# A change to a kernel

A Trainium2 kernel in raw Bass. Each change is traced through the code before it is run; then its result is given, and at the end why.

## The inputs

From the reference program:

~~~python
D_MODEL = 1024
BATCH = 1
SEQ = 1024
DEPTH = 1
MIX_WIDTH = D_MODEL
ATTN_HEAD_DIM = 64
ATTN_WIDTH = MIX_WIDTH // 2
ATTN_HEADS = ATTN_WIDTH // ATTN_HEAD_DIM
ATTN_KV_HEADS = ATTN_HEADS // 4
ATTN_KV_WIDTH = ATTN_KV_HEADS * ATTN_HEAD_DIM
WINDOW = 128
ATTN_BLOCK = 128
HGRN_KEY_DIM = 128
HGRN_WIDTH = MIX_WIDTH - ATTN_WIDTH
HGRN_HEADS = HGRN_WIDTH // HGRN_KEY_DIM
HGRN_VAL_DIM = HGRN_WIDTH // HGRN_HEADS
HGRN_KEY_WIDTH = HGRN_HEADS * HGRN_KEY_DIM
CHUNK = 64
IN_SPLITS = (ATTN_WIDTH, ATTN_KV_WIDTH, ATTN_KV_WIDTH, HGRN_KEY_WIDTH, HGRN_KEY_WIDTH, HGRN_WIDTH, HGRN_WIDTH)
IN_COLS = sum(IN_SPLITS)
IN_OFFSETS = tuple(int(s) for s in np.cumsum(IN_SPLITS)[:-1])
D_FF = ((8 * D_MODEL) // 3 + 255) // 256 * 256
CONV_WIDTH = 3
N_MOD = 6
EPS = 1e-6
POOL_WIDTH = D_MODEL // 2
POOL_WINDOWS = (2, 4, 8, 16)
N_POOL_GROUPS = len(POOL_WINDOWS)
POOL_GROUP_DIM = POOL_WIDTH // N_POOL_GROUPS
DIFF_HEAD_DIM = 64
N_DIFF_HEADS = D_MODEL // (4 * DIFF_HEAD_DIM)
def setup_inputs(seed=0):
    out = dict(first_inputs(seed))
    for name, value in second_inputs(seed + 1).items():
        if name != "x":
            out[name + "_2"] = value
    return out
def setup_inputs(seed=0):
    import zlib
    import numpy as np
    out = dict(_drawn_inputs(seed))
    spreads = {}
    factors = {'mix_norm_g': 3.098,
     'attn_sinks': 64.0,
     'attn_out_g': 9.968,
     'hgrn_lb_logits': 6.619,
     'hgrn_out_g': 5.482,
     'ffn_norm_g': 3.048,
     'conv_b': 8.0,
     'lam_q1_2': 5.934,
     'lam_k1_2': 5.034,
     'lam_q2_2': 64.0,
     'lam_k2_2': 64.0}
    for name, (base, spread) in spreads.items():
        noise = np.random.default_rng([zlib.crc32(name.encode()), seed]).standard_normal(out[name].shape)
        drawn = base * np.exp(spread * noise) if base else spread * noise
        out[name] = jnp.asarray(drawn.astype(out[name].dtype))
    for name, factor in factors.items():
        out[name] = (out[name] * factor).astype(out[name].dtype)
    return out
~~~

## The kernel

This version passes the check below. Parts that the changes do not touch are left out, as marked.

~~~python
import numpy as np
import concourse.bass as bass
from concourse import mybir
from concourse.alu_op_type import AluOpType as ALU
F32 = mybir.dt.float32
F32R = mybir.dt.float32r
U32 = mybir.dt.uint32
ACT = mybir.ActivationFunctionType
AX = mybir.AxisListType
P = 128
D = 1024
T = 1024
KD = D // P
NB = T // P
HALF = 512
FF = 2816
FT = FF // P
FG = FT // 2
EPS = 1e-6
# ... lines 20 to 22 left out
LEVELS = 7
# ... lines 24 to 29 left out
T_F, T_Q, T_I, T_G, T_QA, T_KA, T_VA = 0, 4, 8, 12, 16, 20, 21
# ... lines 31 to 33 left out
M_SHIFT, M_SCALE, M_GATE, M_SHIFT_F, M_SCALE_F, M_GATE_F = (8 * n for n in range(6))
ADA_CHUNK = 512
ADA_FIRST = 4
# ... lines 37 to 42 stand in the diff
for _name, _width in (("c", 8), ("ada_b", 48), ("mix_g", 8), ("b_in", 22), ("attn_g", 4), ("lb0", 4), ("lb1", 4),
                      ("hgrn_g", 4), ("ffn_g", 8), ("cw0", FT), ("cw1", FT), ("cw2", FT), ("cb", FT), ("final_g", 8),
                      ("pool_scale", 4), ("subln", 1), ("pre_g", 8), ("post_g", 8), ("fpre_g", 8), ("fpost_g", 8)):
# ... lines 46 to 48 left out
C_IDENT, C_AMASK, C_LMASK, C_DIST = 0, 128, 384, 384 + LEVELS * 64
# ... lines 50 to 53 left out
U_POOL = U_FFN1 + 6 * FG
# ... lines 55 to 61 left out
UNITS = U_FFN2 + 6 * FG
UPTO = {1: U_OUT, 2: U_OUT, 3: U_OUT, 4: U_FFN1, 5: U_POOL, 6: U_KV, 7: U_BR_B, 8: U_FFN2}
def build(nc, wstream, x_t, ada, cols_d, const_d, sinks_d, lams_d, pool_mix, x_spill, out, upto=99):
# ... lines 65 to 72 left out
    def small(name, n):
        nonlocal o
        t = at(name, [P, n], F32, o)
        o += -(-4 * n // 32) * 32
        return t
# ... lines 78 to 81 left out
    ones = small("ones", 1)
    eps = small("eps", 1)
    warm = small("warm", 1)
    cond = small("cond", 8)
    mod = small("mod", 48)
    gain_m = small("gain_m", 8)
    gain_f = small("gain_f", 8)
    lb = small("lb", 4)
    one_minus_lb = small("one_minus_lb", 4)
# ... lines 91 to 101 stand in the diff
    hg_part = small("hg_part", 8)
    hg_rms = small("hg_rms", 32)
    hg_rinv = small("hg_rinv", 32)
# ... lines 105 to 144 left out
    ada_acc4 = wk("ada_acc4", [P, ADA_FIRST, ADA_CHUNK], F32, 4)
    sq = [wk(f"sq{s}", [P, T], F32, 64 + 4 * s) for s in range(2)]
    sq_sum = wk("sq_sum", [P, T], F32, 0)
    sg = [wk(f"sg{s}", [P, T], F32, 4 + 4 * s) for s in range(2)]
    sg_sum = wk("sg_sum", [P, T], F32, 12)
    y_acc = wk("y_acc", [P, KD, T], F32, 4)
# ... lines 151 to 173 left out
    y2 = xk("y2", [P, KD, T], F32, 48)
    post_t = [wk(f"post_t{s}", [P, T], F32, 8 + 4 * s) for s in range(2)]
    mix_t = [wk(f"mix_t{s}", [P, T], F32, 64 + 4 * s) for s in range(2)]
    ps = [nc.alloc_psum_tensor(f"ps{s}", [P, T], F32) for s in range(4)]
    ident = const[:, C_IDENT:C_IDENT + P]
    def score_bank(n):
        return ps[(3, 0)[n // 2 % 2]][:, (n % 2) * HALF:(n % 2 + 1) * HALF]
    def col(name, n=0, w=1):
        return cols[:, COLS[name][0] + n:COLS[name][0] + n + w]
    def colv(name):
        return cols[:, COLS[name][0]:COLS[name][0] + COLS[name][1]].rearrange("p (n a) -> p n a", a=1)
    def half(t, h):
        return t[:, h * HALF:(h + 1) * HALF]
    def sem(name):
        return nc.alloc_semaphore(name)
    class Chain:
# ... lines 190 to 193 left out
        def step(self, ins):
            ins.then_inc(self.s, 1)
            self.n += 1
        def wait(self, back=0):
            self.eng.wait_ge(self.s, self.value() - back if back else self.value())
# ... lines 199 to 207 left out
    x_ready = [sem(f"x_ready{j}") for j in range(2)]
    ada_first_ready = [sem(f"ada_first_ready{j}") for j in range(ADA_FIRST)]
    cond_ready, ones_ready, eps_ready = sem("cond_ready"), sem("ones_ready"), sem("eps_ready")
# ... lines 211 to 218 stand in the diff
    f_ready, g_ready, hg_act = sem("f_ready"), sem("g_ready"), sem("hg_act")
    hg_k, hg_b, hg_d, hg_qe, hg_e, hg_qem, hg_kem, hg_p = (
        sem(n) for n in ("hg_k", "hg_b", "hg_d", "hg_qe", "hg_e", "hg_qem", "hg_kem", "hg_p"))
    hg_vs, hg_vt, hg_v, hg_kt, hg_ktok, hg_kv, hg_ss, hg_s, hg_cp, hg_dg, hg_dc, hg_o, hg_sq = (
        sem(n) for n in ("hg_vs", "hg_vt", "hg_v", "hg_kt", "hg_ktok", "hg_kv", "hg_ss", "hg_s", "hg_cp", "hg_dg",
                         "hg_dc", "hg_o", "hg_sq"))
# ... lines 225 to 227 left out
        sem(n) for n in ("at_q", "at_s", "at_m", "at_e", "at_t", "at_pt", "at_o", "at_done"))
    at_sq, at_on, at_ot = sem("at_sq"), sem("at_on"), sem("at_ot")
    mixed_hi, mixed_ready = sem("mixed_hi"), sem("mixed_ready")
    x_back = sem("x_back")
# ... lines 232 to 238 stand in the diff
    ba_full, ba_free = sem("ba_full"), sem("ba_free")
    gate_full, gate_tanh, gate_used = sem("gate_full"), sem("gate_tanh"), sem("gate_used")
    q_free, kv_free = sem("q_free"), sem("kv_free")
    vd_t, vd_ready, df_qs, df_s, df_m, df_ex, df_a, df_t, df_atr, df_pv, df_oc = (
        sem(n) for n in ("vd_t", "vd_ready", "df_qs", "df_s", "df_m", "df_ex", "df_a", "df_t", "df_atr",
                         "df_pv", "df_oc"))
# ... lines 245 to 247 left out
    o2_free, x_back2, post_scaled, post_even, post_odd, tile_sums = (
        sem(n) for n in ("o2_free", "x_back2", "post_scaled", "post_even", "post_odd", "tile_sums"))
# ... lines 250 to 279 left out
            for s in range(2):
                load_unit(2 * i + s, s)
# ... lines 282 to 290 stand in the diff
                else:
                    pool.wait_ge(added, count + k)
                    pool.tensor_tensor(total[:, :], total[:, :], src[k % 2][:, :], ALU.add).then_inc(added, 1)
        add_squares(sq, sq_sum, sq_ready, sq_added, 0)
        pool.wait_ge(ones_ready, 1)
        def split(u, s, i, first=False):
# ... lines 297 to 299 left out
            pool.tensor_tensor(w_hi[s][:, :], raw[s][:, :], ones[:, :].broadcast_to([P, 1024]),
# ... lines 301 to 309 left out
        with pool.Fori(0, HEADS) as h:
# ... lines 311 to 313 left out
            pool.tensor_tensor(d_s[0].rearrange("p (c t) -> p c t", c=NB), b3[:, :, P - 1:P].broadcast_to([P, NB, P]),
                               b3, ALU.subtract).then_inc(hg_d, 1)
            for lv in range(LEVELS - 1):
                m = P >> (lv + 1)
                dst = d_s[(lv + 1) % 2].rearrange("p (b a m) -> p b a m", a=2, m=m)
                b4 = b_c.rearrange("p (b a m) -> p b a m", a=2, m=m)
                mid = b4[:, :, 0, m - 1:m].broadcast_to([P, T // (2 * m), m])
                pool.wait_ge(hg_e, 7 * h + (lv + 1))
                pool.tensor_tensor(dst[:, :, 0, :], mid, b4[:, :, 0, :], ALU.subtract)
                pool.tensor_tensor(dst[:, :, 1, :], b4[:, :, 1, :], mid, ALU.subtract).then_inc(hg_d, 1)
# ... lines 324 to 326 left out
        for g in range(HEADS):
            o_g = xw[:, T_QA + g, :].rearrange("p (n f) -> p n f", n=NB)
            pool.tensor_tensor(o_g, o_g, at_rinv[:, :].rearrange("p (n a) -> p n a", a=1).broadcast_to([P, NB, P]),
# ... lines 330 to 342 left out
        def post_odd_tiles(m, tmp):
            for k in range(1, KD, 2):
                pool.wait_ge(post_scaled, KD * m + k + 1)
                pool.tensor_tensor(x[:, k, :], x[:, k, :], tmp[k % 2][:, :], ALU.add).then_inc(post_odd, 1)
# ... lines 347 to 350 left out
    def _(pe):
# ... lines 352 to 368 left out
        def first_pair(u0, hi, lo, ready, count, dst=(ps[0], ps[1])):
            lead = 2
            pe.wait_ge(w_split, 2 * u0 + 2)
            for n in range(KD + lead):
                for s, k in ((0, n), (1, n - lead)):
                    if not 0 <= k < KD:
                        continue
                    if s == 0:
                        pe.wait_ge(ready, count + k + 1)
                    elif k == 0:
                        pe.wait_ge(w_split, 2 * u0 + 4)
                    mm = unit_tile(dst[s], s, 1, k * P, hi, lo, first_k=k, start=(k == 0), stop=(k == KD - 1))
                    if k == KD - 1:
                        mm.then_inc(unit_done, 1)
        def unit_half(dst, s, hf, hi, lo):
            sl = slice(hf * HALF, (hf + 1) * HALF)
            for k in range(KD):
                wsl = slice(k * P, (k + 1) * P)
                pe.matmul(dst, w_hi[s][:, wsl], hi[:, k, sl], start=(k == 0), stop=False)
                pe.matmul(dst, w_hi[s][:, wsl], lo[:, k, sl], start=False, stop=False)
                mm = pe.matmul(dst, w_lo[s][:, wsl], hi[:, k, sl], start=False, stop=(k == KD - 1))
# ... lines 390 to 393 left out
        def branch(u0, hi, lo, full, free):
            with pe.Fori(0, 2) as i:
                for s in range(2):
                    pe.wait_ge(w_split, 2 * (2 * i + (u0 + s)) + 2)
# ... lines 398 to 417 stand in the diff
            return mm
        pe.wait_ge(ones_ready, 1)
        pe.wait_ge(const_ready, 16)
        norm(0)
# ... lines 422 to 428 stand in the diff
            pe.wait_ge(ada_rest_acc, j + 1)
            for n in range(4):
# ... lines 431 to 443 stand in the diff
                pe.wait_ge(w_split, 4 * n + (2 * (U_IN + ATTN_UNITS + f // 2) + 2))
            pe.wait_ge(fill_used, 4 * n + (f + 1))
            mm = unit_half(half(ps[3], 1), f // 2, f % 2, h_hi, h_lo)
            mm.then_inc(unit_done if f % 2 else fill_full, 1)
        def window(n, first=False, with_ada=False):
            kcs = (1,) if first else (0, 1)
            def turn(j):
                pe.wait_ge(at_e, 2 * n + (j + 1))
                pe.wait_ge(at_pt, 2 * n + (j + 1))
                for kc in kcs:
                    for g in range(HEADS):
                        mm = pe.transpose(ps[2][:, (kc * HEADS + g) * P:(kc * HEADS + g + 1) * P],
                                          at_p[j][:, g * 256 + kc * P:g * 256 + (kc + 1) * P], ident)
# ... lines 457 to 503 left out
        with pe.Fori(0, HEADS) as h:
# ... lines 505 to 508 left out
            for n, lv in enumerate(LEVEL_ORDER):
# ... lines 510 to 515 left out
                src = p_s[lv % 3] if lv < LEVELS - 1 else p_next
# ... lines 517 to 519 left out
                bank = score_bank(n)
# ... lines 521 to 561 left out
        gemm(KD, U_OUT, h_hi, h_lo, out_free, first=1)
        norm(1)
        if upto < 5:
            return
        def ffn_phase(f, u0, hready):
# ... lines 567 to 569 left out
            def down(i, unit):
                pe.wait_ge(f["act_ready"], 2 * i)
                for n in range(KD):
# ... lines 573 to 575 left out
                    if n >= 2:
                        pe.wait_ge(f["dn_free"], 8 * i + (n - 9))
# ... lines 578 to 582 left out
            with pe.Fori(1, FG) as i:
# ... lines 584 to 586 left out
                down(i, 6 * i + u0)
                for k in range(2):
                    pe.wait_ge(f["dn_free"], 8 * i + (k - 1))
# ... lines 590 to 602 stand in the diff
        gemm(4, U_POOL, h_hi, h_lo, pl_free, first=1)
        gemm(4, U_Q, h_hi, h_lo, q_free)
        pe.wait_ge(pl_w, 16)
        for g in range(4):
            pe.wait_ge(pl_pooled, g + 1)
            pe.wait_ge(pl_ready, g - 1) if g >= 2 else None
            for h in range(2):
                mm = pe.matmul(half(ps[2 + g % 2], h), pool_w[:, g, :], half(pool_d[:, g, :], h), start=True,
# ... lines 611 to 633 left out
        def gate_half(h, i):
# ... lines 635 to 638 left out
            mm = unit_half(half(ps[3], 1), s, hf, h_hi, h_lo)
            mm.then_inc(unit_done if hf else gate_full, 1)
        with pe.Fori(0, HEADS) as h:
            diff_scores(h, 0)
            gate_half(h, 0)
            for i in range(NB):
                pe.wait_ge(df_a, NB * h + (i + 1))
                for kc in range(i + 1):
                    mm = pe.transpose(ps[2][:, kc * P:(kc + 1) * P], df_e[0][:, kc * P:(kc + 1) * P], ident)
# ... lines 648 to 665 left out
        branch(U_BR_B, do_hi, do_lo, bb_full, bb_free)
        first_pair(U_OUT2, h_hi, h_lo, mx_ready, 0, dst=(ps[2], ps[3]))
        gemm(KD, U_OUT2, h_hi, h_lo, o2_free, first=1)
# ... lines 669 to 677 stand in the diff
        norm(6)
    @block.scalar
    def _(act):
        chain = Chain(act, act_chain)
        def root_table():
            act.wait_ge(eps_ready, 1)
            act.activation(warm[:, :], eps[:, :], ACT.Sqrt)
        def squares(n, src, ready, gain=None):
            root_table()
# ... lines 687 to 702 stand in the diff
                act.activation(h_hi[:, k, :], sq[k % 2][:, :], ACT.Identity,
                               bias=(mod[:, shift + k:shift + k + 1] if shift is not None else 0.0)).then_inc(nrm_hi, 1)
        act.dma_start(const[:, :], const_d).then_inc(const_ready, 16)
# ... lines 706 to 708 left out
        act.activation(cond[:, :], col("c", 0, 8), ACT.Silu).then_inc(cond_ready, 1)
        act.wait_ge(eps_ready, 1)
        norm(0, x, lambda k: act.wait_ge(x_ready[k // 4], 16))
        act.wait_ge(mod_first, 1)
        norm_split(0, M_SHIFT)
# ... lines 714 to 717 left out
        for s, t in enumerate((T_VA, T_KA)):
            act.wait_ge(unit_done, U_IN + s + 1)
            act.activation(xw[:, t, :], ps[s][:, :], ACT.Identity, bias=col("b_in", t)).then_inc(in_free, 1)
        with act.Fori(1, ATTN_UNITS // 2) as i:
            for s in range(2):
                act.wait_ge(unit_done, 2 * i + (U_IN + s + 1))
                act.wait_ge(cols_ready, 16)
                act.activation(xw[:, 2 * i + (T_QA + s - 2), :], ps[s][:, :], ACT.Identity,
                               bias=colv("b_in")[:, 2 * i + (T_QA + s - 2), :]).then_inc(in_free, 1)
# ... lines 727 to 729 left out
        def window(n, first=False):
            lo = P if first else 0
            def exps(j):
                act.wait_ge(at_m, 2 * n + (j + 1))
                for g in range(HEADS):
                    part = at_p[j][:, g * 256 + lo:(g + 1) * 256]
                    act.activation(part, part, ACT.Exp, bias=at_neg[:, 4 * j + g:4 * j + g + 1],
# ... lines 737 to 741 left out
            def filled(f):
# ... lines 743 to 748 left out
                act.activation(xw[:, 2 * n + s, hf * HALF:(hf + 1) * HALF], half(ps[3], 1), ACT.Identity,
                               bias=colv("b_in")[:, 2 * n + s, :]).then_inc(fill_used, 1)
# ... lines 751 to 765 left out
        for h in range(HEADS):
            act.activation(xw[:, T_F + h, :], xw[:, T_F + h, :], ACT.Identity, scale=one_minus_lb[:, h:h + 1],
                           bias=lb[:, h:h + 1]).then_inc(hg_act, 1)
# ... lines 769 to 831 left out
        act.activation(hg_rms[:, :], hg_ssq[:, :], ACT.Sqrt, bias=eps[:, :], scale=1.0 / P).then_inc(hg_root, 1)
        act.activation(at_rms[:, :], at_ssq[:, :], ACT.Sqrt, bias=eps[:, :], scale=1.0 / (4 * P)).then_inc(hg_root, 1)
        for h in range(HEADS):
# ... lines 835 to 837 left out
            act.activation(h_hi[:, 2 * h + 1, :], ps[2 + h % 2][:, :], ACT.Copy, scale=col("attn_g", h)).then_inc(mixed_hi, 1)
        if upto < 4:
            return
        norm(1, x, lambda k: act.wait_ge(out_free, 2 + k + 1))
        norm_split(1, M_SHIFT_F)
        if upto < 5:
            return
        def ffn_phase(f, conv, u0):
            def tile(i, t, tail=False):
                act.wait_ge(unit_done, u0 + 2 * t + 1 if tail else 6 * i + (u0 + 4 * t - 1))
                if conv:
                    act.wait_ge(cols_ready, 16)
                    act.activation(conv_u[:, :], ps[2 * t][:, :], ACT.Identity, scale=colv("cw2")[:, 2 * i + t, :],
                                   bias=colv("cb")[:, 2 * i + t, :]).then_inc(f["conv0"], 1)
# ... lines 852 to 860 left out
                tile(0, t, tail=True)
            with act.Fori(1, FG) as i:
# ... lines 863 to 871 stand in the diff
        act.wait_ge(fin_x, KD)
        act.dma_start(x_spill, x).then_inc(spilled, 16)
# ... lines 874 to 882 left out
        with act.Fori(0, 2) as i:
            for s in range(2):
                act.wait_ge(unit_done, 2 * i + (U_Q + s + 1))
                act.wait_ge(spilled, 16)
                act.activation(qo[:, 2 * i + s, :], ps[s][:, :], ACT.Copy, scale=DH ** -0.5).then_inc(q_free, 1)
        for g in range(4):
            act.wait_ge(pl_mixed, g + 1)
            act.activation(br_hi[:, g, :], ps[2 + g % 2][:, :], ACT.Copy, scale=col("pool_scale", g)).then_inc(pl_hi, 1)
        act.wait_ge(q_free, 2 + 4)
        act.sem_inc(ba_free, 2)
        with act.Fori(0, KD // 2) as i:
            for s in range(2):
# ... lines 895 to 899 left out
                act.activation(gated[:, 2 * i + s, :], ps[s][:, :], ACT.Copy, scale=0.5).then_inc(ba_free, 1)
# ... lines 901 to 905 left out
        for base_t, dst in ((0, df_kv[:, :, 0, :]), (4, vt)):
            with act.Fori(0, 2) as i:
                for s in range(2):
                    act.wait_ge(unit_done, 2 * i + (U_KV + base_t + s + 1))
                    act.wait_ge(pl_pooled, 4)
                    act.activation(dst[:, 2 * i + s, :], ps[s][:, :], ACT.Copy).then_inc(kv_free, 1)
# ... lines 912 to 916 left out
        with act.Fori(0, HEADS) as h:
            act.activation(df_k[:, :], df_kv[:, h, 0, :], ACT.Copy)
            act.activation(df_q[:, 0, :], qo[:, h, 0:P], ACT.Copy).then_inc(df_qs, 1)
            for i in range(NB):
                nk = (i + 1) * P
                act.wait_ge(df_m, NB * h + (i + 1))
                for c in range(2):
                    ins = act.activation(df_e[c][:, 0:nk], df_e[c][:, 0:nk], ACT.Exp, bias=df_neg[:, c:c + 1],
# ... lines 925 to 933 left out
                act.activation(gate_t[i % 2][:, :], half(ps[3], 1), ACT.Tanh, scale=0.5).then_inc(gate_tanh, 1)
# ... lines 935 to 944 left out
        act.activation(df_rms[:, :], df_ssq[:, :], ACT.Sqrt, bias=eps[:, :], scale=1.0 / P).then_inc(df_root, 1)
# ... lines 946 to 948 left out
        for h in range(HEADS):
            act.wait_ge(df_ot, h + 1)
            act.activation(do_hi[:, h, :], ps[h][:, :], ACT.Copy, scale=subln8[:, :]).then_inc(do_hi_ready, 1)
# ... lines 952 to 957 left out
        def out2_tile(k):
            act.wait_ge(unit_done, U_OUT2 + k + 1)
            act.activation(y2[:, k, :], ps[k % 2 if k >= 2 else 2 + k][:, :], ACT.Copy).then_inc(o2_free, 1)
            act.wait_ge(o2_free, 2 + k + 1)
        norm(4, y2, out2_tile)
        root_table()
        for k in range(KD):
            act.wait_ge(post_odd if k % 2 else post_even, k // 2 + 1)
# ... lines 966 to 973 stand in the diff
        ffn_phase(ffn[1], False, U_FFN2)
        norm(6, y_acc, lambda k: act.wait_ge(ffn[1]["dn_free"], 8 * (FG - 1) + k + 1))
# ... lines 976 to 980 left out
    def _(dve):
        chain = Chain(dve, dve_chain)
        def add_square(n, k):
            m = KD * SQ_RUN[n]
            dve.wait_ge(sq_ready, m + k + 1)
# ... lines 986 to 1000 stand in the diff
                    ins = dve.tensor_tensor(h_lo[:, k, :], sq[k % 2][:, :], h_hi[:, k, :].bitcast(F32), ALU.subtract)
                else:
                    ins = dve.scalar_tensor_tensor(h_lo[:, k, :], sq[k % 2][:, :], mod[:, shift + k:shift + k + 1],
                                                   h_hi[:, k, :].bitcast(F32), ALU.add, ALU.subtract)
                ins.then_inc(h_ready, 1)
            for k in range(KD):
# ... lines 1007 to 1014 stand in the diff
            w = ADA_CHUNK // 2
            for k in range(KD):
                for hh in range(2):
                    sl = slice(hh * w, (hh + 1) * w)
                    if k == 0:
                        ins = dve.tensor_scalar(dst[:, sl], src[:, k, sl], cond[:, 0:1], None, ALU.mult)
                    else:
                        chain.wait(1)
                        ins = dve.scalar_tensor_tensor(dst[:, sl], src[:, k, sl], cond[:, k:k + 1], dst[:, sl],
                                                       ALU.mult, ALU.add)
                    if inc is not None and k == KD - 1 and hh == 1:
                        ins.then_inc(inc, 1)
                    else:
                        chain.step(ins)
        dve.wait_ge(cols_ready, 16)
        dve.wait_ge(cond_ready, 1)
        for j in range(ADA_FIRST):
# ... lines 1032 to 1045 stand in the diff
                                            ALU.add, lam_s[:, 0:1]))
        dve.tensor_tensor_reduce(lams[:, 128:192], lams[:, 128:192], lams[:, 192:256], 1.0, 0.0, ALU.mult,
                                 ALU.add, lam_s[:, 1:2]).then_inc(lam_ready, 1)
        dve.wait_ge(lam_exp, 2)
        chain.step(dve.tensor_scalar(one_minus_lb[:, :], lb[:, :], -1.0, 1.0, ALU.mult, ALU.add))
        chain.step(dve.tensor_tensor(neg_lam[:, :], lam_s[:, 3:4], lam_s[:, 2:3], ALU.subtract))
        chain.step(dve.tensor_scalar(subln8[:, :], col("subln"), 1.0 - LAMBDA_INIT, None, ALU.mult))
        chain.wait()
        chain.step(dve.tensor_scalar(neg_lam[:, :], neg_lam[:, :], -LAMBDA_INIT, None, ALU.add))
        mod_v = mod[:, 16:48].rearrange("p (j n) -> p j n", n=4)
        ada_b_v = col("ada_b", 16, 32).rearrange("p (j n) -> p j n", n=4)
# ... lines 1057 to 1060 left out
        def ada_mod(j):
            dve.wait_ge(ada_rest_sum, j + 1)
            dve.tensor_tensor(mod_v[:, j, :], ps[3][:, HALF:HALF + 4], ada_b_v[:, j, :], ALU.add).then_inc(mod_rest, 1)
# ... lines 1064 to 1078 left out
        def window(n, first=False, with_ada=False, last=False):
# ... lines 1080 to 1083 left out
            for j in range(2):
# ... lines 1085 to 1088 left out
                chain.wait()
                chain.step(dve.tensor_reduce(at_max[:, hd], p_v[j][:, :, lo:], AX.X, ALU.max))
                chain.wait()
                chain.step(dve.tensor_tensor(at_max[:, hd], at_max[:, hd], sinks[:, hd], ALU.max))
                chain.wait()
# ... lines 1094 to 1102 left out
            for j in range(2):
# ... lines 1104 to 1106 left out
                chain.wait()
                chain.step(dve.reciprocal(at_rec[:, hd], at_sum[:, hd]))
                chain.wait()
# ... lines 1110 to 1137 left out
        chain.wait(1)
        chain.step(dve.memset(resets.rearrange("p (c t) -> p c t", c=NB)[:, :, 0:1], 0.0))
        chain.wait()
        dve.wait_ge(f_ready, HEADS)
        lmask = const[:, C_LMASK:C_LMASK + LEVELS * 64].bitcast(U32).rearrange("p (l t) -> p l t", l=LEVELS)
        def copy_scores(h, n):
# ... lines 1144 to 1152 left out
            dst = s_t.rearrange("p (c b a m) -> p c b a m", c=NB, a=2, m=m)[:, :, :, 1, :]
            msk = lmask[:, lv, :].rearrange("p (a b m) -> p a b m", a=1, m=m).broadcast_to([P, NB, P // (2 * m), m])
            dat = score_bank(n).rearrange("p (c b m) -> p c b m", c=NB, m=m)
            dve.copy_predicated(dst, msk, dat).then_inc(hg_cp, 1)
# ... lines 1157 to 1163 left out
        def state_step(h, c):
# ... lines 1165 to 1168 left out
            chain.wait()
            ins = dve.scalar_tensor_tensor(state[:, (c + 1) * P:(c + 2) * P], state[:, c * P:(c + 1) * P],
# ... lines 1171 to 1177 left out
        def decays(h, ahead=0):
            dve.tensor_tensor_scan(b_c, resets, xw[:, (T_LN + ahead) + h, :], 0.0, ALU.mult, ALU.add).then_inc(hg_b, 1)
        def hgrn_head(h, last=False):
            dve.tensor_scalar(k_f, xw[:, T_F + h, :], -1.0, 1.0, ALU.mult, ALU.add).then_inc(hg_k, 1)
# ... lines 1182 to 1224 left out
        dve.reciprocal(hg_rinv[:, :], hg_rms[:, :]).then_inc(hg_inv, 1)
        dve.reciprocal(at_rinv[:, :], at_rms[:, :]).then_inc(hg_inv, 1)
        dve.wait_ge(hg_inv, 1)
        dve.wait_ge(hg_sq, HEADS + 1)
        def hg_gate(h):
            dve.wait_ge(hg_ot, h + 1)
            dve.wait_ge(hg_act, 3 + HEADS)
            dve.scalar_tensor_tensor(xw[:, T_G + h, :], ps[h % 2][:, :], col("hgrn_g", h), xw[:, T_G + h, :], ALU.mult,
                                     ALU.mult).then_inc(hg_done, 1)
        def mixed_low(h):
# ... lines 1235 to 1238 left out
            dve.scalar_tensor_tensor(h_lo[:, 2 * h + 1, :], ps[2 + h % 2][:, :], col("attn_g", h),
                                     h_hi[:, 2 * h + 1, :].bitcast(F32), ALU.mult, ALU.subtract).then_inc(mixed_ready, 1)
        for h in range(HEADS):
            dve.tensor_tensor(hb[:, 12 + h, :].rearrange("p (c t) -> p c t", c=NB),
                              xw[:, T_I + h, :].rearrange("p (c t) -> p c t", c=NB),
                              hg_rinv[:, 8 * h:8 * h + 8].rearrange("p (c a) -> p c a", a=1).broadcast_to([P, NB, P]),
# ... lines 1245 to 1256 left out
        gate_m = mod[:, M_GATE:M_GATE + 8]
        gate_f = mod[:, M_GATE_F:M_GATE_F + 8]
        dve.sem_inc(out_free, 2)
        for n in range(KD):
            dve.wait_ge(unit_done, U_OUT + n + 1)
            dve.scalar_tensor_tensor(x[:, n, :], ps[n % 2][:, :], gate_m[:, n:n + 1], x[:, n, :],
                                     ALU.mult, ALU.add).then_inc(out_free, 1)
# ... lines 1264 to 1270 stand in the diff
            def product(i, t, first=False):
                u, v = ps[2 * t], ps[2 * t + 1]
                if conv:
                    dve.wait_ge(f["conv0"], 2 * i + (t + 1))
                    chain.step(dve.scalar_tensor_tensor(conv_u[:, 1:], u[:, 0:T - 1], colv("cw1")[:, 2 * i + t, :],
                                                        conv_u[:, 1:], ALU.mult, ALU.add))
                    chain.wait()
                    dve.scalar_tensor_tensor(conv_u[:, 2:], u[:, 0:T - 2], colv("cw0")[:, 2 * i + t, :],
                                             conv_u[:, 2:], ALU.mult, ALU.add).then_inc(f["conv"], 1)
# ... lines 1280 to 1288 left out
            def down(i, unit, last=False):
                for n in range(KD):
# ... lines 1291 to 1294 left out
                    residual(n, ps[2 + n % 2]).then_inc(f["dn_free"], 1)
                    if last and n:
                        add_square(last_norm, n - 1)
# ... lines 1298 to 1301 left out
            with dve.Fori(1, FG) as i:
# ... lines 1303 to 1308 left out
                chain.leave(FG - 1)
            down(FG, u0 + 6 * FG - 2, last=True)
# ... lines 1311 to 1331 stand in the diff
        if upto < 6:
            return
        dve.wait_ge(pl_free, 2 + 4)
        for g, w in enumerate(WINDOWS):
            p = pool_p[:, g, :]
            src = p
            if g:
                dve.wait_ge(pl_pooled, g)
            for r in range(g + 1):
                sh = 1 << r
                dst = pool_s[r % 2]
                chain.wait()
                dve.tensor_copy(dst[:, 0:sh], src[:, 0:sh])
                chain.step(dve.tensor_tensor(dst[:, sh:], src[:, sh:], src[:, 0:T - sh], ALU.add))
                src = dst
            chain.wait()
            edge = pool_s[(g + 1) % 2][:, 0:16]
            chain.step(dve.tensor_tensor(edge, src[:, 0:16], const[:, C_CNT + 16 * g:C_CNT + 16 * g + 16], ALU.mult))
            chain.wait()
            dve.tensor_tensor(pool_d[:, g, 0:16], edge, p[:, 0:16], ALU.subtract)
            dve.scalar_tensor_tensor(pool_d[:, g, 16:], src[:, 16:], 1.0 / w, p[:, 16:], ALU.mult,
                                     ALU.subtract).then_inc(pl_pooled, 1)
        for g in range(4):
            dve.wait_ge(pl_hi, g + 1)
            dve.scalar_tensor_tensor(br_lo[:, g, :], ps[2 + g % 2][:, :], col("pool_scale", g),
# ... lines 1357 to 1360 left out
        bias = const[:, C_DIST:C_DIST + T]
# ... lines 1362 to 1366 left out
        def diff_head(h, gate):
            for i in range(NB):
# ... lines 1369 to 1371 left out
                chain.wait()
# ... lines 1373 to 1377 left out
                chain.wait()
# ... lines 1379 to 1385 left out
                chain.wait()
                chain.step(dve.scalar_tensor_tensor(df_ratio[:, :], df_rec[:, 1:2], df_sum[:, 0:1], neg_lam[:, :],
                                                    ALU.mult, ALU.mult))
                chain.wait()
                dve.scalar_tensor_tensor(df_e[0][:, 0:nk], df_e[1][:, 0:nk], df_ratio[:, :], df_e[0][:, 0:nk],
                                         ALU.mult, ALU.add).then_inc(df_a, 1)
# ... lines 1392 to 1396 left out
        def gate_a(n, hf, t):
            sl = slice(hf * HALF, (hf + 1) * HALF)
            return dve.scalar_tensor_tensor(gated[:, n, sl], t[:, :], 1.0, gated[:, n, sl], ALU.add, ALU.mult)
        def gate_b_tile(n, hf, t):
            return dve.tensor_scalar(gate_b[:, n - KD, hf * HALF:(hf + 1) * HALF], t[:, :], 1.0, None, ALU.add)
# ... lines 1402 to 1406 left out
        for h in range(2):
            for i in range(NB):
                sl = slice(i * P, (i + 1) * P)
                ins = dve.tensor_tensor_reduce(vt[:, h, sl], qo[:, h, sl], qo[:, h, sl], 1.0, 0.0, ALU.mult, ALU.add,
# ... lines 1411 to 1413 left out
        chain.step(dve.reciprocal(df_rinv[:, :], df_rms[:, :]))
        chain.wait()
        for h in range(HEADS):
            o_h = qo[:, h, :].rearrange("p (n f) -> p n f", n=NB)
            dve.tensor_tensor(o_h, o_h, df_rinv[:, NB * h:NB * h + NB].rearrange("p (n a) -> p n a", a=1)
                              .broadcast_to([P, NB, P]), ALU.mult).then_inc(df_on, 1)
# ... lines 1420 to 1430 left out
        for n in range(KD):
# ... lines 1432 to 1435 left out
            chain.step(dve.scalar_tensor_tensor(mix_t[n % 2][:, :], ps[n % 2][:, :], 0.5, gate_b[:, n, :], ALU.mult,
                                                ALU.mult))
            chain.wait()
            dve.tensor_tensor(gated[:, n, :], gated[:, n, :], mix_t[n % 2][:, :], ALU.add).then_inc(bb_free, 1)
# ... lines 1440 to 1464 stand in the diff
        dve.wait_ge(y_zero, 1)
# ... lines 1466 to 1472 stand in the diff
    r = np.arange(P)
    t[:, C_IDENT:C_IDENT + P] = np.eye(P)
    rel = P + r[:, None] - np.arange(2 * P)[None, :]
# ... lines 1476 to 1491 left out
def branch_units(w):
    u = up_units(w)
    return u.reshape(KD // 2, 2, P, HALF).transpose(0, 2, 1, 3).reshape(KD // 2, P, D)
def ffn_units(first, second, down):
    a, b = up_units(first), up_units(second)
    d = down.reshape(FG, 2, P, 2, 4, P).transpose(0, 3, 2, 4, 1, 5).reshape(FT, P, D)
    order = [a[0], b[0], a[1], b[1]]
    for i in range(1, FG):
        order += [a[2 * i], b[2 * i], d[2 * i - 2], d[2 * i - 1], a[2 * i + 1], b[2 * i + 1]]
    return np.stack(order + [d[FT - 2], d[FT - 1]])
def kernel(**inputs):
# ... lines 1503 to 1505 left out
    heads = np.arange(D // 2).reshape(2, HEADS, DH).transpose(1, 0, 2).reshape(-1)
# ... lines 1507 to 1548 left out
~~~

## The check

Each version is built for the chip and then run in the instruction-level simulator with its race detector on. The run must end, and the outputs must be finite and agree with the reference within bounds. A version can fail by a data race, a semaphore race, a deadlock, NaN or inf, wrong values, a read of memory that it has not written, or a refusal by the build. The simulator fills memory that was never written with NaN and refuses most reads of bytes that still belong to an earlier tile.

## Change 1, to the kernel above

~~~diff
--- before.py
+++ after.py
@@ -37,6 +37,7 @@
 ADA_REST = 8
 SQ_RUN = {0: 0, 1: 1, 2: 2, 4: 3, 5: 4, 6: 5}
 ADD_RUN = {0: 0, 1: 1, 2: 2, 4: 3, 6: 4}
+NORM_BANK = {0: 3, 1: 3, 2: 2, 3: 3, 4: 2, 5: 3, 6: 0}
 ADA_BLOCKS = ADA_REST - 3
 COLS = {}
 _n = 0
@@ -91,11 +92,7 @@
     subln8 = small("subln8", 1)
     neg_lam = small("neg_lam", 1)
     lam_s = small("lam_s", 4)
-    rms = small("rms", 8)
-    rinv = small("rinv", 8)
-    ms3 = small("ms3", 8)
-    rms3 = small("rms3", 8)
-    rinv3 = small("rinv3", 8)
+    eps_sq = small("eps_sq", 1)
     gain_3 = small("gain_3", 8)
     chunk_decay = small("chunk_decay", 8)
     hg_ssq = small("hg_ssq", 32)
@@ -211,8 +208,8 @@
     ada_first_acc, ada_first_sum, mod_first = sem("ada_first_acc"), sem("ada_first_sum"), sem("mod_first")
     ada_rest_ready, ada_rest_acc, ada_rest_sum, mod_rest = (sem("ada_rest_ready"), sem("ada_rest_acc"),
                                                             sem("ada_rest_sum"), sem("mod_rest"))
-    sq_ready, sq_added, stat_ready, rms_ready, rinv_ready, rb_ready = (
-        sem("sq_ready"), sem("sq_added"), sem("stat_ready"), sem("rms_ready"), sem("rinv_ready"), sem("rb_ready"))
+    sq_ready, sq_added, stat_ready, rms_ready, rinv_ready = (
+        sem("sq_ready"), sem("sq_added"), sem("stat_ready"), sem("rms_ready"), sem("rinv_ready"))
     nrm_scaled, nrm_hi, h_ready = sem("nrm_scaled"), sem("nrm_hi"), sem("h_ready")
     in_free = sem("in_free")
     fill_full, fill_used = sem("fill_full"), sem("fill_used")
@@ -232,7 +229,7 @@
     out_free = sem("out_free")
     ffn = [{n: sem(f"ffn{b}_{n}") for n in ("conv0", "conv", "silu", "act", "hi", "act_ready", "dn_full",
                                             "dn_free")} for b in (1, 2)]
-    fin_x, fin_ms, sg_ready, sg_added = sem("fin_x"), sem("fin_ms"), sem("sg_ready"), sem("sg_added")
+    fin_x, sg_ready, sg_added = sem("fin_x"), sem("sg_ready"), sem("sg_added")
     spilled = sem("spilled")
     pl_free, pl_w, pl_pooled, pl_mixed, pl_hi, pl_ready = (
         sem(n) for n in ("pl_free", "pl_w", "pl_pooled", "pl_mixed", "pl_hi", "pl_ready"))
@@ -282,9 +279,10 @@
     @block.gpsimd
     def _(pool):
         pool.memset(ones[:, :], 1.0).then_inc(ones_ready, 1)
+        pool.memset(eps_sq[:, :], EPS * EPS)
         pool.memset(eps[:, :], EPS).then_inc(eps_ready, 1)
         def add_squares(src, total, ready, added, count):
-            for k in range(KD):
+            for k in range(KD - 1):
                 pool.wait_ge(ready, count + k + 1)
                 if k == 0:
                     pool.tensor_copy(total[:, :], src[0][:, :]).then_inc(added, 1)
@@ -398,20 +396,17 @@
                     for n in range(2):
                         pe.wait_ge(free, 4 * i + (2 * s + n + 1))
                         unit_tile(ps[n], s, 4, n * 4 * P, hi, lo).then_inc(unit_done if n else full, 1)
-        def token_sums(dst, src):
-            for j in range(NB):
-                mm = pe.matmul(dst[:, j:j + 1], src[:, j * P:(j + 1) * P], ones[:, :], start=True, stop=True)
-            return mm
-        def spread(dst, src):
-            for j in range(NB):
-                mm = pe.matmul(dst[:, j * P:(j + 1) * P], src[:, j:j + 1].broadcast_to([P, P]), ident,
-                               start=True, stop=True)
+        def spread_sums(dst, src, start, stop, factor=ones):
+            for j in range(2):
+                mm = pe.matmul(half(dst, j), factor[:, :].broadcast_to([P, P]), half(src, j), start=start, stop=stop)
+                if stop:
+                    mm.then_inc(stat_ready, 1)
             return mm
         def norm(n):
-            pe.wait_ge(sq_added, KD * (ADD_RUN[n] + 1))
-            token_sums(ps[3], sq_sum).then_inc(stat_ready, 1)
-            pe.wait_ge(rinv_ready, n + 1)
-            spread(ps[2], rinv).then_inc(rb_ready, 1)
+            pe.wait_ge(sq_added, (KD - 1) * (ADD_RUN[n] + 1))
+            spread_sums(ps[NORM_BANK[n]], sq_sum, True, False)
+            pe.wait_ge(sq_ready, KD * (SQ_RUN[n] + 1))
+            spread_sums(ps[NORM_BANK[n]], sq[1], False, True)
         def transposes(dst, src, n=NB):
             for j in range(n):
                 mm = pe.transpose(dst[:, j * P:(j + 1) * P], src[:, j * P:(j + 1) * P], ident)
@@ -422,7 +417,7 @@
         for j in range(16):
             if j % 4 == 0:
                 pe.wait_ge(ada_first_acc, j // 4 + 1)
-            mm = pe.matmul(ps[3][:, 16 + j:17 + j], ada_acc4[:, j // 4, (j % 4) * P:(j % 4 + 1) * P], ones[:, :],
+            mm = pe.matmul(ps[2][:, j:j + 1], ada_acc4[:, j // 4, (j % 4) * P:(j % 4 + 1) * P], ones[:, :],
                            start=True, stop=True)
         mm.then_inc(ada_first_sum, 1)
         def ada_chunk(j):
@@ -431,13 +426,13 @@
                 mm = pe.matmul(ps[3][:, HALF + n:HALF + n + 1], ada_rest[:, 0, n * P:(n + 1) * P], ones[:, :],
                                start=True, stop=True)
             mm.then_inc(ada_rest_sum, 1)
-        pe.wait_ge(mod_first, 1)
         first_pair(U_IN, h_hi, h_lo, h_ready, 0)
         ada_chunk(0)
         with pe.Fori(1, ATTN_UNITS // 2) as i:
             gemm_pair(i, U_IN, h_hi, h_lo, in_free)
             ada_chunk(i)
         pe.wait_ge(in_free, 2 + 1)
+        pe.wait_ge(mod_first, 1)
         transposes(ps[2], xw[:, T_VA, :]).then_inc(va_t, 1)
         def fill(n, f):
             if f % 2 == 0:
@@ -590,13 +585,16 @@
                     up(1, k, 6 * i + (u0 + 2 + k))
             down(FG, u0 + 6 * FG - 2)
         ffn_phase(ffn[0], U_FFN1, KD)
-        pe.wait_ge(sq_added, KD * (ADD_RUN[2] + 1))
-        token_sums(ps[3], sq_sum)
-        pe.wait_ge(sg_added, KD)
-        token_sums(ps[3][:, NB:], sg_sum).then_inc(stat_ready, 2)
-        pe.wait_ge(rinv_ready, 4)
-        spread(ps[2], rinv3).then_inc(rb_ready, 1)
-        spread(ps[3], rinv).then_inc(rb_ready, 1)
+        pe.wait_ge(sq_added, (KD - 1) * (ADD_RUN[2] + 1))
+        spread_sums(ps[0], sq_sum, True, False)
+        spread_sums(ps[1], sq_sum, True, False, eps)
+        pe.wait_ge(sg_added, KD - 1)
+        spread_sums(ps[1], sg_sum, False, False)
+        pe.wait_ge(sq_ready, KD * (SQ_RUN[2] + 1))
+        spread_sums(ps[1], sq[1], False, False, eps)
+        pe.wait_ge(sg_ready, KD)
+        spread_sums(ps[1], sg[1], False, True)
+        spread_sums(ps[0], sq[1], False, True)
         if upto < 6:
             return
         first_pair(U_POOL, h_hi, h_lo, h_ready, 2 * KD)
@@ -669,9 +667,9 @@
         norm(4)
         for k in range(KD):
             pe.wait_ge(sq_ready, KD * SQ_RUN[5] + k + 1)
-            token_sums(ps[3][:, NB * (k + 1):], sq[k % 2]).then_inc(tile_sums, 1)
-        pe.wait_ge(rinv_ready, 6)
-        spread(ps[2], rinv).then_inc(rb_ready, 1)
+            mm = spread_sums(ps[NORM_BANK[5]], sq[k % 2], k == 0, k == KD - 1)
+            if k < KD - 1:
+                mm.then_inc(tile_sums, 1)
         if upto < 9:
             return
         ffn_phase(ffn[1], U_FFN2, 3 * KD)
@@ -687,16 +685,20 @@
             for k in range(KD):
                 ready(k)
                 if k >= 2:
-                    act.wait_ge(sq_added, KD * ADD_RUN[n] + k - 1)
+                    act.wait_ge(sq_added, (KD - 1) * ADD_RUN[n] + k - 1)
                 act.activation(sq[k % 2][:, :], src[:, k, :], ACT.Square).then_inc(sq_ready, 1)
                 if gain is not None:
                     if k >= 2:
                         act.wait_ge(sg_added, k - 1)
                     act.activation(sg[k % 2][:, :], src[:, k, :], ACT.Square, scale=gain(k)).then_inc(sg_ready, 1)
-        def norm(n, src, ready, gain=None):
-            squares(n, src, ready, gain)
-            act.wait_ge(stat_ready, n + 1)
-            act.activation(rms[:, :], ps[3][:, 0:NB], ACT.Sqrt, bias=eps[:, :], scale=1.0 / D).then_inc(rms_ready, 1)
+        def roots(n, dst, src, bias):
+            for j in range(2):
+                act.wait_ge(stat_ready, 2 * n + j + 1)
+                act.activation(half(dst, j), half(src, j), ACT.Sqrt, bias=bias[:, :], scale=1.0 / D).then_inc(rms_ready, 1)
+        def norm(n, src, ready):
+            squares(n, src, ready)
+            bank = ps[NORM_BANK[n]]
+            roots(n, bank, bank, eps)
         def norm_split(m, shift=None):
             for k in range(KD):
                 act.wait_ge(nrm_scaled, KD * m + k + 1)
@@ -863,9 +865,9 @@
                 for t in range(2):
                     tile(i, t)
         ffn_phase(ffn[0], True, U_FFN1)
-        norm(2, x, lambda k: act.wait_ge(ffn[0]["dn_free"], 8 * (FG - 1) + k + 1), gain=lambda k: col("final_g", k))
-        act.wait_ge(fin_ms, 1)
-        act.activation(rms3[:, :], ms3[:, :], ACT.Sqrt, bias=eps[:, :], scale=1.0 / D).then_inc(rms_ready, 1)
+        squares(2, x, lambda k: act.wait_ge(ffn[0]["dn_free"], 8 * (FG - 1) + k + 1), gain=lambda k: col("final_g", k))
+        roots(2, ps[2], ps[1], eps_sq)
+        roots(3, ps[3], ps[0], eps)
         norm_split(2)
         if upto < 6:
             return
@@ -966,8 +968,7 @@
             if k >= 2:
                 act.wait_ge(tile_sums, k - 1)
             act.activation(sq[k % 2][:, :], x[:, k, :], ACT.Square).then_inc(sq_ready, 1)
-        act.wait_ge(stat_ready, 6)
-        act.activation(rms[:, :], ms3[:, :], ACT.Sqrt, bias=eps[:, :], scale=1.0 / D).then_inc(rms_ready, 1)
+        roots(5, ps[NORM_BANK[5]], ps[NORM_BANK[5]], eps)
         norm_split(3)
         if upto < 9:
             return
@@ -986,15 +987,15 @@
             if k == 0:
                 dve.tensor_copy(sq_sum[:, :], sq[0][:, :]).then_inc(sq_added, 1)
             else:
-                dve.wait_ge(sq_added, KD * ADD_RUN[n] + k)
+                dve.wait_ge(sq_added, (KD - 1) * ADD_RUN[n] + k)
                 dve.tensor_tensor(sq_sum[:, :], sq_sum[:, :], sq[k % 2][:, :], ALU.add).then_inc(sq_added, 1)
-        def norm(n, added=KD - 1):
-            for k in range(added, KD):
-                add_square(n, k)
-            dve.wait_ge(rms_ready, n + 1)
-            dve.reciprocal(rinv[:, :], rms[:, :]).then_inc(rinv_ready, 1)
-            dve.wait_ge(rb_ready, n + 1)
-        def norm_split(m, src, gain, shift=None):
+        def norm(n):
+            bank = ps[NORM_BANK[n]]
+            for j in range(2):
+                dve.wait_ge(rms_ready, 2 * n + j + 1)
+                dve.reciprocal(half(bank, j), half(bank, j)).then_inc(rinv_ready, 1)
+            dve.wait_ge(rinv_ready, 2 * n + 2)
+        def norm_split(m, n, src, gain, shift=None):
             def low(k):
                 dve.wait_ge(nrm_hi, KD * m + k + 1)
                 if shift is None:
@@ -1007,8 +1008,8 @@
                 if k >= 2:
                     low(k - 2)
                     dve.wait_ge(h_ready, KD * m + k - 1)
-                dve.scalar_tensor_tensor(sq[k % 2][:, :], src[:, k, :], gain(k), ps[2][:, :], ALU.mult,
-                                         ALU.mult).then_inc(nrm_scaled, 1)
+                dve.scalar_tensor_tensor(sq[k % 2][:, :], src[:, k, :], gain(k), ps[NORM_BANK[n]][:, :],
+                                         ALU.mult, ALU.mult).then_inc(nrm_scaled, 1)
             low(KD - 2)
             low(KD - 1)
         def ada_sum(dst, src, inc=None):
@@ -1032,14 +1033,14 @@
             dve.wait_ge(ada_first_ready[j], 16)
             ada_sum(ada_acc4[:, j, :], ada_first[:, j, :, :], ada_first_acc)
             if j == ADA_FIRST - 2:
-                norm(0, added=KD)
+                norm(0)
         dve.wait_ge(ada_first_sum, 1)
-        chain.step(dve.tensor_tensor(mod[:, 0:16], ps[3][:, 16:32], col("ada_b", 0, 16), ALU.add))
+        chain.step(dve.tensor_tensor(mod[:, 0:16], ps[2][:, 0:16], col("ada_b", 0, 16), ALU.add))
         chain.wait()
         dve.scalar_tensor_tensor(gain_m[:, :], mod[:, M_SCALE:M_SCALE + 8], 1.0, col("mix_g", 0, 8), ALU.add,
                                  ALU.mult).then_inc(mod_first, 1)
         dve.wait_ge(mod_first, 1)
-        norm_split(0, x, lambda k: gain_m[:, k:k + 1], M_SHIFT)
+        norm_split(0, 0, x, lambda k: gain_m[:, k:k + 1], M_SHIFT)
         dve.wait_ge(lam_loaded, 16)
         chain.step(dve.tensor_tensor(one_minus_lb[:, :], col("lb0", 0, 4), col("lb1", 0, 4), ALU.subtract))
         chain.step(dve.tensor_tensor_reduce(lams[:, 0:64], lams[:, 0:64], lams[:, 64:128], 1.0, 0.0, ALU.mult,
@@ -1264,7 +1265,7 @@
             if n:
                 add_square(1, n - 1)
         norm(1)
-        norm_split(1, x, lambda k: gain_f[:, k:k + 1], M_SHIFT_F)
+        norm_split(1, 1, x, lambda k: gain_f[:, k:k + 1], M_SHIFT_F)
         if upto < 5:
             return
         def ffn_phase(f, conv, u0, last_norm, residual):
@@ -1311,21 +1312,11 @@
         ffn_phase(ffn[0], True, U_FFN1, 2,
                   lambda n, acc: dve.scalar_tensor_tensor(x[:, n, :], acc[:, :], gate_f[:, n:n + 1], x[:, n, :],
                                                           ALU.mult, ALU.add))
-        add_square(2, KD - 1)
         chain.step(dve.tensor_tensor(gain_3[:, :], col("final_g", 0, 8), col("pre_g", 0, 8), ALU.mult))
-        dve.wait_ge(rms_ready, 3)
-        dve.reciprocal(rinv[:, :], rms[:, :]).then_inc(rinv_ready, 1)
-        dve.wait_ge(rinv_ready, 3)
-        chain.step(dve.tensor_tensor(ms3[:, :], rinv[:, :], rinv[:, :], ALU.mult))
+        norm(2)
         chain.wait()
-        dve.tensor_tensor(ms3[:, :], ms3[:, :], ps[3][:, NB:2 * NB], ALU.mult).then_inc(fin_ms, 1)
-        dve.wait_ge(rms_ready, 4)
-        chain.step(dve.reciprocal(rinv3[:, :], rms3[:, :]))
-        chain.wait()
-        dve.tensor_tensor(rinv3[:, :], rinv3[:, :], rinv[:, :], ALU.mult).then_inc(rinv_ready, 1)
-        dve.wait_ge(rb_ready, 3)
-        norm_split(2, x, lambda k: gain_3[:, k:k + 1])
-        dve.wait_ge(rb_ready, 4)
+        norm_split(2, 2, x, lambda k: gain_3[:, k:k + 1])
+        norm(3)
         for k in range(KD):
             dve.scalar_tensor_tensor(x[:, k, :], x[:, k, :], col("final_g", k), ps[3][:, :], ALU.mult,
                                      ALU.mult).then_inc(fin_x, 1)
@@ -1440,25 +1431,24 @@
             if n:
                 mixed_low(n - 1)
         mixed_low(KD - 1)
-        def post(m, y, gain, tmp):
+        def post(m, n, y, gain, tmp):
             def add(k):
                 dve.wait_ge(post_scaled, KD * m + k + 1)
                 dve.tensor_tensor(x[:, k, :], x[:, k, :], tmp[k % 2][:, :], ALU.add).then_inc(post_even, 1)
             for k in range(KD):
                 if k >= 2:
                     dve.wait_ge(post_odd if k % 2 else post_even, KD // 2 * m + k // 2)
-                dve.scalar_tensor_tensor(tmp[k % 2][:, :], y[:, k, :], col(gain, k), ps[2][:, :], ALU.mult,
-                                         ALU.mult).then_inc(post_scaled, 1)
+                dve.scalar_tensor_tensor(tmp[k % 2][:, :], y[:, k, :], col(gain, k), ps[NORM_BANK[n]][:, :],
+                                         ALU.mult, ALU.mult).then_inc(post_scaled, 1)
                 if k % 2:
                     add(k - 1)
-        norm(4, added=0)
+        for k in range(KD - 1):
+            add_square(4, k)
+        norm(4)
         dve.wait_ge(x_back2, 16)
-        post(0, y2, "post_g", post_t)
-        dve.wait_ge(tile_sums, KD)
-        dve.tensor_reduce(ms3[:, :], ps[3][:, NB:NB * (KD + 1)].rearrange("p (k j) -> p j k", k=KD), AX.X,
-                          ALU.add).then_inc(stat_ready, 1)
-        norm(5, added=KD)
-        norm_split(3, x, lambda k: col("fpre_g", k))
+        post(0, 4, y2, "post_g", post_t)
+        norm(5)
+        norm_split(3, 5, x, lambda k: col("fpre_g", k))
         if upto < 9:
             return
         dve.memset(y_acc[:, :, :], 0.0).then_inc(y_zero, 1)
@@ -1466,7 +1456,7 @@
         ffn_phase(ffn[1], False, U_FFN2, 6,
                   lambda n, acc: dve.tensor_tensor(y_acc[:, n, :], y_acc[:, n, :], acc[:, :], ALU.add))
         norm(6)
-        post(1, y_acc, "fpost_g", sq)
+        post(1, 6, y_acc, "fpost_g", sq)
     block_cm.__exit__(None, None, None)
 def constants():
     t = np.zeros((P, NCONST), np.float32)
~~~

### Trace

1. Hunks in diff order.
   - NORM_BANK {0:3, 1:3, 2:2, 3:3, 4:2, 5:3, 6:0} is added.
   - The `rms`, `rinv`, `ms3` family is dropped and `eps_sq` [P,1] is added.
   - Semaphores `rb_ready` and `fin_ms` are dropped.
   - GpSimd writes `eps_sq`, and `add_squares` runs 7 trips.
   - PE: `token_sums` and `spread` become `spread_sums`, which raises `stat_ready` once per half on `stop`. `norm` sums `sq_sum`, then `sq[1]`. The ada sums move to `ps[2][:, 0:16]`, the `mod_first` wait moves later, the norm 2/3 block uses `ps[0]` and `ps[1]`, and norm 5 accumulates in `ps[3]`.
   - ACT: `sq_added` counts go to 7 per run, and `roots(n, dst, src, bias)` replaces the [P,8] roots.
   - DVE: `sq_added` counts go to 7 per run. `norm` takes reciprocals per half, and `norm_split` and `post` read `ps[NORM_BANK[n]]`. The `ms3` chain goes.

2. `sq_added` counts. Run 0 is GpSimd with k=0..6, giving 7. Run 1 is `if n: add_square(1, n - 1)` for n=1..7, giving 14. Run 2 is `if last and n: add_square(last_norm, n - 1)`, giving 21. Run 3 is `for k in range(KD - 1)`, giving 28, and run 4 gives 35. PE waits for `(KD - 1) * (ADD_RUN[n] + 1)`, the same numbers. ACT at k=7 waits for 7*ADD_RUN+6, the addition of square 5, so `sq[1]` is free. The counts agree.

3. `stat_ready` counts. Norm 0 gives 1,2 and norm 1 gives 3,4. The joint block gives 5,6 from `spread_sums(ps[1], sg[1], False, True)` and 7,8 from `spread_sums(ps[0], sq[1], False, True)`. Norms 4, 5 and 6 give 9,10, 11,12 and 13,14. `roots(n)` waits for 2n+j+1, which matches, and `rms_ready` and `rinv_ready` follow the same numbering.

4. Operands. The stationary operand is a [P,1] scalar broadcast to [P,P], and the moving operand is [P,512] fp32. Each output is 512 fp32 = 2 KiB, one bank. The Trainium skill, in its PSUM page, states that `first_mm` clears only the bank it writes, so groups open in `ps[0]` and `ps[1]` do not disturb each other. ACT and DVE write fp32 into PSUM, which is allowed.

5. Is the algebra kept for the double norm? With S the sum of x² and G the sum of (g·x)², the old factor is r/sqrt(r²G/D+eps) with 1/r² = S/D+eps. That equals 1/sqrt((G+eps·S)/D+eps²). `ps[1]` collects eps·S from `sq_sum` and `sq[1]` plus G from `sg_sum` and `sg[1]`, and the bias is `eps_sq` = EPS*EPS. The values are right.

6. Who orders `eps_sq`? GpSimd writes it just before `pool.memset(eps[:, :], EPS).then_inc(eps_ready, 1)`. Each core works its own 16 partitions in sequence, so completion of the second memset on all cores covers the first. ACT waits for `eps_ready` before any norm. PE reads `eps` after `sq_ready` increments that ACT issued behind that wait.

7. Norm 0, bank `ps[3]`. ACT takes half 0 after `stat_ready` 1 while PE may write half 1, which is another bank. DVE takes each half after its `rms_ready`. Can `ada_chunk(0)` overwrite `ps[3]` at HALF while `norm_split(0)` reads it? `first_pair` waits for `h_ready` 8 first, and the last `low(KD - 1)` follows every scaled read through `nrm_scaled` and `nrm_hi`. That closes it.

8. The ada sums in `ps[2][:, 0:16]` are read by DVE after `ada_first_sum`. The next PE write shown into `ps[2]` is the `va_t` transposes, behind `pe.wait_ge(mod_first, 1)`. Ordered.

9. Norm 1, `ps[3]`. PE waits for `sq_added` 14, issued by DVE behind its `mixed_low` reads. In `norm_split(1)` DVE writes `sq[1]` only after `rms_ready` 4, which needs `stat_ready` 4, raised by the final matmul that reads `sq[1]`. This is the order that protects `sq[1]` in a single norm.

10. Joint norm 2/3, same question for `sq[1]`. PE issues, in order:
    - `spread_sums(ps[1], sq[1], False, False, eps)`
    - `spread_sums(ps[1], sg[1], False, True)` → `stat_ready` 5, 6
    - `spread_sums(ps[0], sq[1], False, True)` → `stat_ready` 7, 8

    The last pair still reads `sq[1]`. ACT's `roots(2, ps[2], ps[1], eps_sq)` waits for 5 and 6 and raises `rms_ready` 5 and 6. DVE runs `norm(2)`, which waits for `rms_ready` 5 and 6 and its own `rinv_ready` 6, and then `norm_split(2, 2, ...)`.

11. First trips of that split. k=0 writes `sq[0]`, whose last reader was DVE's own addition of square 6. k=1 writes `sq[1]` by `dve.scalar_tensor_tensor(sq[k % 2][:, :], ...)`. The only waits in the loop stand under `if k >= 2`. Does anything before k=1 imply `stat_ready` 8? `chain.wait()` concerns DVE's own `gain_3`. `roots(3)` is the first to wait for 7 and 8, and its `rms_ready` 7 and 8 are awaited only in `norm(3)`, after the whole split.

12. Could PE order supply the edge? The Trainium skill's TensorE page says matmuls complete in program order, so `stat_ready` 6 covers everything up to the `ps[1]` stop. The two `ps[0]` matmuls come after it and are covered by nothing. In the old code all PE readers of squares preceded the stat increment that DVE's chain waited on. PE's read of `sq[1]` and DVE's write of `sq[1]` are therefore unordered.

13. Could k=2 repair this? At k=2 `low(0)` waits for `nrm_hi`, and ACT reaches `norm_split(2)` only after `roots(3)`, so `stat_ready` 8 is implied from there on. That comes one tile late. ACT's two half-tile roots, two reciprocals and the k=0 product usually delay k=1 past the two matmuls, so the values probably stay right, but a delay is not a semaphore edge.

14. PSUM in the same block. ACT writes `ps[2]` and `ps[3]` after its squares waited for `dn_free` through tile 7, so DVE's reads of the down sums are finished. `ps[0]` is read by `roots(3)` before ACT's `nrm_hi`, and `first_pair(U_POOL...)` waits for `h_ready` 17. DVE's `ps[3]` reads for `fin_x` precede `pl_pooled`, which PE waits for before writing `ps[3]` there. These are ordered.

15. Norm 5. ACT overwrites `sq[k % 2]` after `tile_sums` k-1, raised by the second half's matmul. Trips 0..6 raise it, and trip 7 raises `stat_ready` 11 and 12 instead. The highest `tile_sums` wait is 6. Norms 4 and 6 each have one stop group, so `sq[1]` is covered before `post` proceeds. Interior lines of `ffn_phase` are left out and not relied on.

16. Weighing. Counts, banks and algebra hold, and no wait cycle appears. One unordered pair remains in the joint norm: PE's moving read of `sq[1]` for `ps[0]` against DVE's k=1 write. It is missing from the order on every schedule, so a detector that works from ordering should report a data race there. Only a detector that needs overlap in time would let the version pass.

Verdict before the run: it fails with a data race (chance of passing: 10 in 100).

### Result

The version failed with a data race.

~~~text
RaceCondition: Single-core race (core 0)
WRITE(sq1_108) without proper synchronization with prior op READ(sq1_108) which is PE instruction #5463, but this WRITE is only synchronized with PE instructions through #5462.
Prior Instruction I-2540 :  PE Matmult out=[dt.float32@ps0_set:[[1024, 128], [1, 512]]] in=[dt.float32@sq1_108_set:[[1024, 128], [1, 512]], dt.float32@ones_59_set:[[1, 128], [0, 128]]] start_tensor_calc=False stop_tensor_calc=True tile_size=(128, 128) tile_position=(0, 0)  update:S[stat_ready]++1
Current Instruction I-7207 : DVE TensorScalarPtr out=[dt.float32@sq1_108_set:[[1024, 128], [1, 1024]]] in=[dt.float32@xw_98_set+1024:[[26624, 128], [1, 1024]], dt.float32@gain_3_72_set+1:[[8, 128], [1, 1]], dt.float32@ps2_set:[[1024, 128], [1, 1024]]] op0=AluOpType.mult reverse0=False op1=AluOpType.mult reverse1=False apply_transpose=False is_tensor_scalar_addr=False is_scalar_tensor_tensor=True is_tensor_tensor_scan=False negate_second_output=False  update:S[nrm_scaled]++1
~~~

## Trying a fix

Steps 10 to 12 found this fault. PE #5463 is the `ps0` half-0 read of `sq1_108`, raising `stat_ready` to 7; #5462 raised it to 6, which is all that `rms_ready` 6 carries. DVE's I-7207 is the k=1 product. The split needs `stat_ready` 8 first; one DVE wait leaves every bank and count unchanged.

~~~diff
--- before.py
+++ after.py
@@ -1316,4 +1316,5 @@
         norm(2)
         chain.wait()
+        dve.wait_ge(stat_ready, 2 * 3 + 2)
         norm_split(2, 2, x, lambda k: gain_3[:, k:k + 1])
         norm(3)
~~~

The wait for `stat_ready` 8 puts both `ps[0]` matmuls, the last readers of `sq[1]`, before any write of the split. PE raises 7 and 8 without needing anything later from DVE, so no wait cycle arises. Increments 9 and up follow the counted ones on PE, so no semaphore race is added. No count or space changes. The remaining risk is a second fault in a later norm that this race hid. Chance of passing: 86 in 100.

The patched version passed the check.

The pass confirms that the missing edge was the only fault this check reports; the patched version was not run on a chip. The wait cures the fault, since `stat_ready` 8 follows PE's last read of `sq[1]`. It gives up the overlap of the k=0 product, which writes only `sq[0]`, with the two `ps[0]` matmuls. The same wait placed just before k=1 would keep that overlap.

## Why change 1 failed

The deciding rule is that a write to bytes another engine reads needs a semaphore edge from that read; the Trainium skill's overview says the engines synchronize only through semaphores. Before the change, PE read no `sq[1]` in the joint norm: DVE added it to `sq_sum` itself, ahead of its own write. The edge is missing on a chip too, where it is untried whether k=1 could overtake the matmuls.

The trace in hindsight. The forecast was right, and steps 10 to 12 decided it: each increment covers only the reads up to it, and k=1 waits for neither of the later two. Step 13's "usually delay k=1 past the two matmuls" is an estimate of time that the simulator result does not test. The patched version differs by one wait and passes, which bears out steps 10 to 12.

To carry over. When one reduction is split into two groups with separate completion increments and a consumer starts on the first, list every operand the second group still reads and check that each buffer's next writer is ordered after that read, by a wait for the second increment or by a chain of waits that implies it.
